# A change to a kernel

A Trainium2 kernel in Tile for eight cores. Each change is traced through the code before it is run; then its result is given, and at the end why.

## The inputs

From the reference program:

~~~python
D_MODEL = 1024
BATCH = 1
SEQ = 512
DEPTH = 1
D_MIX = D_MODEL
D_HG = D_MIX // 2
HG_HEAD_DIM = 128
HG_HEADS = D_HG // HG_HEAD_DIM
D_RG = D_MIX - D_HG
RG_BLOCKS = 8
RG_BLOCK_DIM = D_RG // RG_BLOCKS
RG_CONV_W = 4
RG_CONV_LEFT = RG_CONV_W // 2
RG_C = 8.0
D_FF = 2816
CHUNK = 64
EPS = 1e-6
N_MOD = 9
IN_COLS = 5 * D_HG + 2 * D_RG
kernel_name = "hymba_hgrn2_rglru_macaron_adaln"
~~~

The reference program's inputs, by name, type and shape, before any split over the cores:

~~~text
x: bfloat16 [1, 512, 1024]
c: bfloat16 [1, 1024]
w_ada: bfloat16 [1, 1024, 9216]
b_ada: bfloat16 [1, 9216]
ffn1_norm: bfloat16 [1, 1024]
ffn1_w1: bfloat16 [1, 1024, 2816]
ffn1_w3: bfloat16 [1, 1024, 2816]
ffn1_w2: bfloat16 [1, 2816, 1024]
mix_norm: bfloat16 [1, 1024]
w_in: bfloat16 [1, 1024, 3584]
hg_lb_fwd: bfloat16 [2, 512]
hg_lb_bwd: bfloat16 [2, 512]
hg_out_norm: bfloat16 [1, 128]
rg_conv_w: bfloat16 [1, 4, 512]
rg_conv_b: bfloat16 [1, 512]
rg_wa_fwd: bfloat16 [1, 8, 64, 64]
rg_ba_fwd: bfloat16 [1, 512]
rg_wx_fwd: bfloat16 [1, 8, 64, 64]
rg_bx_fwd: bfloat16 [1, 512]
rg_lam_fwd: bfloat16 [1, 512]
rg_wa_bwd: bfloat16 [1, 8, 64, 64]
rg_ba_bwd: bfloat16 [1, 512]
rg_wx_bwd: bfloat16 [1, 8, 64, 64]
rg_bx_bwd: bfloat16 [1, 512]
rg_lam_bwd: bfloat16 [1, 512]
w_out: bfloat16 [1, 1024, 1024]
ffn2_norm: bfloat16 [1, 1024]
ffn2_w1: bfloat16 [1, 1024, 2816]
ffn2_w3: bfloat16 [1, 1024, 2816]
ffn2_w2: bfloat16 [1, 2816, 1024]
final_norm: bfloat16 [1024]
~~~

## The kernel

This version passes the check below. Parts that the changes do not touch are left out, as marked.

~~~python
import numpy as np
import ml_dtypes
from concourse import mybir
import concourse.bass as bass
F32 = mybir.dt.float32
BF = mybir.dt.bfloat16
U8 = mybir.dt.uint8
AF = mybir.ActivationFunctionType
OP = mybir.AluOpType
ET = mybir.EngineType
G8 = [list(range(8))]
EPS = 1e-6
W8 = ("core_a", "core_b", "hbm")
NPBF = ml_dtypes.bfloat16
LV = 7
LNEXP = "natural_log_exp_and_others"
EXPTH = "exp_and_others"
SILUSET = "silu_and_others"
def input_shard_spec():
    s = {
        "x": (None, W8, None), "c": (None, W8), "w_ada": (None, W8, None),
        "ffn1_w1": (None, None, W8), "ffn1_w3": (None, None, W8), "ffn1_w2": (None, W8, None),
# ... lines 23 to 32 left out
def _tables():
    i = np.arange(128)
    u, t = i[:, None], i[None, :]
    X = u ^ t
    fl, ms = [], []
    s64, t64 = (i % 64)[:, None], np.arange(64)[None, :]
    X64 = s64 ^ t64
    for d in (0, 1):
# ... lines 41 to 56 left out
        for lv in range(LV - 1):
            m = 1 << lv
            strict = (s64 < t64) if d == 0 else (s64 > t64)
            mk.append((X64 >= m) & (X64 < 2 * m) & strict)
        mk.append(np.broadcast_to((i < 64)[:, None] if d == 0 else (i >= 64)[:, None], (128, 64)))
        ms.append(np.concatenate([c.astype(np.uint8) for c in mk], 1))
    return np.stack(fl).astype(NPBF), np.stack(ms)
def _static():
    i = np.arange(128)
    ident = (i[:, None] == i[None, :]).astype(np.float32)
    dup = ((i[:, None] % 64) == (i[None, :] % 64)).astype(np.float32)
    return np.concatenate([ident, dup, np.ones((128, 128), np.float32)], 1).astype(NPBF)
def kernel(tc, ins, outs):
    with tc.manual_schedule(engines={ET.Activation, ET.PE, ET.DVE, ET.SP, ET.Pool}):
        _body(tc, ins, outs)
def _body(tc, ins, outs):
    nc = tc.nc
    V, S, P, T, Q = nc.vector, nc.scalar, nc.gpsimd, nc.tensor, nc.sync
# ... lines 75 to 80 left out
    with (
        tc.sbuf_pool(name="sb", bufs=1) as sb,
        tc.sbuf_pool(name="wk", bufs=2) as wk,
        tc.psum_pool(name="psp", bufs=3) as psp,
        tc.psum_pool(name="pse", bufs=2) as pse,
        tc.psum_pool(name="pss", bufs=2) as pss_,
        tc.psum_pool(name="ps1", bufs=1) as ps1,
    ):
        ring = [0]
        def psum(name="p", dt=F32, shape=(128, 512), pool=None):
            if pool is None:
                pool = (psp, pse, pss_, psp, pse, pss_, psp)[ring[0] % 7]
                ring[0] += 1
            return pool.tile(list(shape), dt, name=name, tag="p")
        def warm(n, rhs, pool=None):
            d = psum("pw", pool=pool) if pool else ps1.tile([128, 512], F32, name="po")
            for _ in range(n):
                T.matmul(d[:], lhsT=rhs[:, 0:128], rhs=rhs, start=True, stop=True)
        kp = lambda ap: ap.rearrange("(k p) c -> p k c", p=128)
        rows = lambda ap: ap.rearrange("(j p) -> j p", p=128)
        zer = sb.tile([128, 512], BF, name="zer")
        st1 = sb.tile([32, 128], BF, name="st1")
        st2 = sb.tile([128, 128], BF, name="st2")
# ... lines 104 to 106 left out
        stat = sb.tile([128, 384], BF, name="stat")
        ident, dup, ones = stat[:, 0:128], stat[:, 128:256], stat[:, 256:384]
        xo = sb.tile([64, 1024], BF, name="xo")
        stc = sb.tile([1, 128], BF, name="stc")
        S.dma_start(out=stat[:], in_=stat_d[:, :])
        Q.dma_start(out=xo[:], in_=ins["x"][0])
        wadaA = sb.tile([128, 2048], BF, name="wadaA", tag="wg")
        Q.dma_start(out=wadaA[:], in_=ins["w_ada"][0, :, 0:2048])
        w1, w3, w2 = [None, None], [None, None], [None, None]
        def load_ffn(n, gate=None):
            f = "ffn%d_" % (n + 1)
            w1[n] = sb.tile([128, 8, 352], BF, name=f + "w1", tag="w1")
            w3[n] = sb.tile([128, 8, 352], BF, name=f + "w3", tag="w3")
            w2[n] = sb.tile([128, 3, 1024], BF, name=f + "w2", tag="w2")
# ... lines 121 to 123 left out
            r1, r3 = kp(ins[f + "w1"][0]), kp(ins[f + "w3"][0])
            for k in (slice(0, 1), slice(1, 3), slice(3, 4), slice(4, 8)) if n == 0 else (slice(0, 4), slice(4, 8)):
                if n == 0 and k.start == 3:
                    yield
# ... lines 128 to 137 left out
        def gate_load(eng, i, j):
            nm = "rg_%s_%s" % (("ba", "bx", "lam")[j], ("fwd", "bwd")[i])
            eng.dma_start(out=st2[37 + j:38 + j, 64 * i:64 * i + 64], in_=ins[nm][0:1, :])
        mhalf = sb.tile([128, 1], F32, name="mhalf")
        epst = sb.tile([128, 2], F32, name="epst")
        P.memset(mhalf[:], -0.5)
        P.memset(epst[:, 0:1], EPS)
        P.memset(epst[:, 1:2], 1e-18)
        P.dma_start(out=stc[:], in_=ins["c"][0:1, :])
        evA_ = sb.tile([128, 8, 16], F32, name="meA")
        xT = sb.tile([128, 8, 8, 64], BF, name="xT", tag="fe")
        with tc.collective(replica_groups=G8, shared_outs=[evA_[:], xT[:]], sems=5, stream="m") as cc:
# ... lines 150 to 156 left out
            def mods_mm(w, a, b, name, recv=True):
                n = b - a
                pm = psum("pm" + name)
                for j in range(n):
                    T.matmul(pm[:, j:j + 1], lhsT=w[:, (a + j) * 128:(a + j + 1) * 128], rhs=cs[:], start=True, stop=True)
                mine = sb.tile([128, n], F32, name="mm" + name)
                V.tensor_copy(mine[:], pm[:, 0:n])
                return mine, sb.tile([128, 8, n], F32, name="me" + name) if recv else None
            def mods_sum(m, ev, bias):
                V.tensor_reduce(m, ev[:].rearrange("p r j -> p j r"), mybir.AxisListType.X, OP.add)
                V.tensor_tensor(m, m, bias, OP.add)
            ssq = sb.tile([64, 2], F32, name="ssq")
            mse = sb.tile([64, 1], F32, name="mse")
            rst = sb.tile([64, 1], F32, name="rst")
            dg = sb.tile([64, 64], BF, name="dg")
            xnT = sb.tile([128, 8, 64], BF, name="xnT")
            S.preload_act_table_set(SILUSET)
            warm(8, zer[:])
            scr = wk.tile([64, 1024], BF, name="scr", tag="za")
# ... lines 176 to 179 left out
            V.scalar_tensor_tensor(mse[:], ssq[:, 0:1], 1024.0 * EPS, ssq[:, 1:2], OP.add, OP.add)
            P.tensor_tensor(rst[:], mse[:], mhalf[0:64, 0:1], OP.pow)
            P.dma_start(out=st2[24:32, :], in_=rows(ins["final_norm"]))
            P.dma_start(out=st2[32:33, :], in_=ins["hg_out_norm"][0:1, :])
            pst = psum("pstc", BF, (128, 1))
            T.transpose(pst[:], stc[:], ident[0:1, 0:1])
            cs = sb.tile([128, 1], BF, name="cs")
            S.activation(cs[:], pst[:], AF.Silu)
            V.tensor_scalar(dg[:], ident[0:64, 0:64], rst[:], 32.0, OP.mult, OP.mult)
            mineA, _ = mods_mm(wadaA, 0, 16, "a", False)
            px = [psum("px%d" % i, F32, (128, 256)) for i in range(2)]
            for k in range(8):
                T.matmul(px[k // 4][:, k % 4 * 64:k % 4 * 64 + 64], lhsT=xo[:, k * 128:(k + 1) * 128], rhs=dg[:], start=True, stop=True)
            p1 = psum("pst1", BF, (128, 32))
            T.transpose(p1[:], st1[:], ident[0:32, 0:32])
            v1 = sb.tile([128, 24], F32, name="v1")
            flx = xnT[:].rearrange("p d t -> p (d t)")
# ... lines 197 to 210 left out
        ga1 = sb.tile([128, 8], F32, name="ga1")
        evA = sb.tile([128, 16], F32, name="evA")
        mods_sum(evA[:], evA_, v1[:, 0:16])
        V.scalar_tensor_tensor(ga1[:], evA[:, 8:16], 1.0, v1[:, 16:24], OP.add, OP.mult)
        wa = sb.tile([128, 128], BF, name="wa")
        wx = sb.tile([128, 128], BF, name="wx")
        rxp = sb.tile([128, 516], BF, name="rxp")
        Vv = sb.tile([128, 4, 128], BF, name="Vv")
        V0 = sb.tile([128, 4, 128], BF, name="V0")
        V1 = sb.tile([128, 4, 128], BF, name="V1")
        f3 = sb.tile([128, 3, 512], BF, name="f3")
        Sin = sb.tile([128, 4, 128], BF, name="Sin")
# ... lines 223 to 228 left out
        wadaB = sb.tile([128, 3072], BF, name="wadaB", tag="wbig")
# ... lines 230 to 237 left out
        win = sb.tile([128, 8, 512], BF, name="win")
        winr = kp(ins["w_in"][0])
        Q.dma_start(out=win[:, :, 0:128], in_=winr[:, :, bass.ds(head * 128, 128)])
        tabs = sb.tile([128, ntab], BF, name="tabs")
        Q.dma_start(out=tabs[:], in_=tabs_d.rearrange("d p c -> p d c")[:, bass.ds(dr, 1), :].rearrange("p d c -> p (d c)"))
        msk = sb.tile([128, 8, 64], U8, name="msk")
# ... lines 244 to 247 left out
        wadaC = sb.tile([128, 4096], BF, name="wadaC", tag="hev2")
        def loads2(mine):
            V.tensor_copy(wadaC[0:1, 0:1], mine)
            Q.dma_start(out=wadaC[:], in_=ins["w_ada"][0, :, 5120:9216])
            Q.dma_start(out=win[:, :, 128:256], in_=winr[:, :, bass.ds(dr * 512 + head * 128 + 512, 128)])
            Q.dma_start(out=win[:, :, 384:448], in_=winr[:, :, bass.ds(pid * 64 + 3072 - dr * 512, 64)])
            Q.dma_start(out=win[:, :, 448:512], in_=winr[:, :, bass.ds(pid * 64 + 2560 + dr * 512, 64)])
        h1 = sb.tile([128, 8, 512], BF, name="h1", tag="hev")
        for k in range(8):
            xk = xT[:, k].rearrange("p r t -> p (r t)")
            if k % 3 == 1:
                S.activation(h1[:, k, :], xk, AF.Identity, scale=ga1[:, k:k + 1], bias=evA[:, k:k + 1])
            else:
                V.tensor_scalar(h1[:, k, :], xk, ga1[:, k:k + 1], evA[:, k:k + 1], OP.mult, OP.add)
        vdr = V.partition_id() % 2
        pdr = P.partition_id() % 2
        MT = [(0, 128), (128, 128), (256, 96)]
        PC = [(0, 2), (2, 4), (4, 6), (6, 7), (7, 8)]
        def ffn_up(n, rhs, ksplit, mid):
            hid = sb.tile([128, 3, 512], BF, name="hid%d" % n, tag="hid")
            acc = [(psum("pa"), psum("pb")) for _ in MT]
            def mm(mi, which, k):
                m0, mw = MT[mi]
                w = (w1, w3)[which][n]
                T.matmul(acc[mi][which][0:mw, :], lhsT=w[:, k, m0:m0 + mw], rhs=rhs(k), start=(k == 0), stop=(k == 7))
# ... lines 273 to 276 left out
            for mi, (m0, mw) in enumerate(MT):
# ... lines 278 to 281 left out
                sl = wk.tile([128, 512], BF, name="sl")
# ... lines 283 to 287 left out
        def residual(xold, sums, gate, ga, name, send, lag=2, filler=None, defer=None):
            xnew = sb.tile([128, 8, 64], F32, name="x" + name, tag="xres" + name[-1])
            xg = sb.tile([128, 8, 64], BF, name="xg" + name, tag="xg")
            sq = wk.tile([128, 8, 64], BF, name="sq")
            rr = sb.tile([128, 1, 64], BF, name="rr" + name)
            pss = ps1.tile([128, 64], F32, name="po")
            def ss(a, b):
                for d in range(a, b):
                    T.matmul(pss[:], lhsT=ones, rhs=sq[:, d, :], start=(d == 0), stop=(d == 7))
            late = []
            for a, b, pr in sums:
                if len(late) >= lag:
                    ss(*late.pop(0))
                late.append((a, b))
                if gate is None:
                    V.tensor_tensor(xnew[:, a:b, :], pr[:].rearrange("p (d t) -> p d t", t=64), xold[:, a:b, :], OP.add)
                else:
                    for d in range(a, b):
                        V.scalar_tensor_tensor(xnew[:, d, :], pr[:, (d - a) * 64:(d - a + 1) * 64], gate[:, d:d + 1],
                                               xold[:, d, :], OP.mult, OP.add)
                S.activation(sq[:, a:b], xnew[:, a:b, :], AF.Square)
                V.tensor_tensor(xg[:, a:b, :], xnew[:, a:b, :], ga[:, a:b].unsqueeze(2).broadcast_to([128, b - a, 64]), OP.mult)
                send(xg, a, b)
            def end():
# ... lines 312 to 315 left out
                ms = wk.tile([128, 64], F32, name="ms")
                S.activation(ms[:], pss[:], AF.Ln, scale=1.0 / 1024, bias=epst[:, 0:1])
                S.activation(rr[:, 0, :], ms[:], AF.Exp, scale=-0.5)
                send(rr, None, None)
                if filler:
                    sg_ = sb.tile([1, 1, 64], BF, name="sg_")
                    S.activation(sg_[:, 0, :], ms[0:1, :], AF.Exp, scale=0.5)
                    send(sg_, "rms", None)
                    filler[2]()
            if defer is not None:
                defer.append(end)
            else:
                end()
            return xnew, xg, rr
        class Gather:
            def __init__(self, name, pieces, tag):
                self.ev = sb.tile([128, 8, 8, 64], BF, name="hev" + name, tag=tag)
                self.er = sb.tile([128, 1, 8, 64], BF, name="her" + name)
                self.eg = sb.tile([1, 1, 8, 64], BF, name="heg" + name)
                self.pieces, self.incs = pieces, []
                self.outs = [self.ev[:], self.er[:], self.eg[:]]
                self.n = len(pieces) + 2
            def start(self, cc, sems):
                self.cc, self.sems = cc, sems
            def send(self, t, a, b):
                dst = self.er[:] if a is None else self.eg[:] if a == "rms" else self.ev[:, a:b]
                src = t[:] if b is None else t[:, a:b, :]
                inc = self.cc.remote_dma_broadcast_einops(dst, src, remote_sem=self.sems[len(self.incs)],
                                                          repeat="R p d t -> S p d R t")
                self.incs.append((inc, dst))
            @property
            def hv(self):
                return self.ev[:].rearrange("p d r t -> p d (r t)")
            def finish(self, part=slice(None)):
                for s_, (inc, dst) in list(zip(self.sems, self.incs))[part]:
                    self.cc.wait_inc(s_, inc, acquire=[dst])
                f = lambda ap: ap.rearrange("p d r t -> p d (r t)")
                return f(self.ev[:]), f(self.er[:])
        evC = sb.tile([128, 8, 32], F32, name="evC")
        def ffn_out(n, hid, xold, gate, ga, name, before, filler, gat):
            before()
            rcv = [sb.tile([128, 8, b - a, 64], BF, name="yrcv%d" % a, tag="yrcv%d" % a) for a, b in PC]
            snd = [sb.tile([128, b - a, 512], BF, name="ysnd%d" % a, tag="ysnd%d" % a) for a, b in PC]
            with tc.collective(replica_groups=G8, shared_outs=[r[:] for r in rcv] + gat.outs + [evC[:]], sems=len(PC) + gat.n + 1, stream="y") as cc:
                incs = []
                pys = {}
                gat.start(cc, cc.sems[len(PC):])
                def mm(dt, k):
                    if dt not in pys:
                        pys[dt] = psum("py")
                    mw = MT[k][1]
                    T.matmul(pys[dt][:], lhsT=w2[n][0:mw, k, dt * 128:(dt + 1) * 128], rhs=hid[0:mw, k, :],
                             start=(k == 0), stop=(k == 2))
# ... lines 369 to 371 left out
                for q, (a, b) in enumerate(PC):
                    for dt in range(a, b):
                        for k in range(2 if dt < 3 else 0, 3):
                            mm(dt, k)
                        py, to, sc_ = pys[dt], snd[q][:, dt - a, :], gate[:, dt:dt + 1]
                        if dt in (2, 4, 6, 7):
                            S.activation(to, py[:], AF.Copy, scale=sc_)
                        else:
                            V.tensor_scalar(to, py[:], sc_, None, OP.mult)
                    incs.append(cc.remote_dma_broadcast_einops(rcv[q][:], snd[q][:], remote_sem=cc.sems[q],
                                                               rearrange="R p d (S t) -> S p R d t"))
                    if q == 2:
                        mine, _ = mods_mm(wadaC, 0, 32, "c", False)
                        incC = cc.remote_dma_broadcast_einops(evC[:], mine[:], remote_sem=cc.sems[-1], repeat="R p f -> S p R f")
                for q in range(len(PC)):
                    cc.wait_inc(cc.sems[q], incs[q], acquire=[rcv[q][:]])
                cc.wait_inc(cc.sems[-1], incC, acquire=[evC[:]])
                def sums():
                    for q, (a, b) in enumerate(PC):
                        pr = psum("pr", F32, (128, (b - a) * 64), pool=pss_)
                        if q >= 2:
                            filler[0](q - 2)
                        for r in range(8):
                            T.matmul(pr[:], lhsT=ident, rhs=rcv[q][:, r].rearrange("p d t -> p (d t)"), start=(r == 0), stop=(r == 7))
                        yield a, b, pr
                xnew, xg, rr = residual(xold, sums(), None, ga, name, gat.send, filler=filler)
                return (xnew, xg, rr) + gat.finish(slice(1, None))
        def ffn_final(n, hv, rsb, bias, after, xold, gate, ga):
            hid = sb.tile([128, 3, 2, 256], BF, name="hid%d" % n, tag="hid")
            snd = [sb.tile([128, 8, 4, 32], BF, name="zsnd%d" % i, tag="ysnd%d" % (2 * i) if i < 3 else "zsnd3") for i in range(4)]
            rcv = [sb.tile([128, 8, 4, 32], BF, name="zrcv%d" % i, tag="yrcv%d" % (2 * i) if i < 3 else "zrcv3") for i in range(4)]
            fin = [sb.tile([128, 256], BF, name="fin%d" % s_) for s_ in range(2)]
            fe2 = sb.tile([128, 2, 8, 256], BF, name="fe2", tag="fe")
            fe = [fe2[:, s_] for s_ in range(2)]
            fr = sb.tile([128, 8, 1], F32, name="fr")
            rs = [sb.tile([128, 1], F32, name="rsf%d" % s_) for s_ in range(2)]
            xn = sb.tile([128, 4, 4, 32], F32, name="xn", tag="xn")
            xf = [sb.tile([128, 2, 32, 4], BF, name="xf%d" % s_) for s_ in range(2)]
            sq = [sb.tile([128, 2, 4, 32, 4], BF, name="sqf%d" % s_) for s_ in range(2)]
            half = lambda ap, s_: ap.rearrange("p (r s t) -> p s r t", s=2, t=32)[:, s_]
            xo_ = xold[:].rearrange("p (q c) (s t) -> p c s q t", c=2, s=2)
            gao = ga.rearrange("p (q c) -> p c q", c=2)
            acc, pys = {}, {}
            def up(s_, mi, which, ks):
                if (s_, mi, which) not in acc:
                    acc[s_, mi, which] = psum("pu", F32, (128, 256))
                m0, mw = MT[mi]
                w = (w1, w3)[which][n]
                for k in ks:
                    T.matmul(acc[s_, mi, which][0:mw, :], lhsT=w[:, k, m0:m0 + mw], rhs=half(hv[:, k, :], s_),
                             start=(k == 0), stop=(k == 7))
            def glu(s_, mi):
                mw = MT[mi][1]
                pa, pb = acc[s_, mi, 0], acc[s_, mi, 1]
                r_ = half(rsb, s_)[0:mw]
                v = lambda ap: ap.rearrange("p (r t) -> p r t", t=32)
                sl = wk.tile([128, 256], BF, name="sl")
                za = wk.tile([128, 256], F32, name="za", tag="za")
                zb = wk.tile([128, 256], BF, name="zb")
                V.tensor_tensor(v(za[0:mw]), v(pa[0:mw, :]), r_, OP.mult)
                S.activation(sl[0:mw], za[0:mw], AF.Silu, bias=bias[0:mw, mi:mi + 1])
                V.tensor_tensor(v(zb[0:mw]), v(pb[0:mw, :]), r_, OP.mult)
                V.scalar_tensor_tensor(hid[0:mw, mi, s_], zb[0:mw], bias[0:mw, 3 + mi:4 + mi], sl[0:mw], OP.add, OP.mult)
            for k in range(4):
                for mi in range(3):
                    for which in range(2):
                        up(0, mi, which, (k,))
                if k == 1:
                    after()
            for mi in range(3):
                for which in range(2):
                    up(0, mi, which, range(4, 8))
                glu(0, mi)
            for which in range(2):
                up(1, 0, which, range(8))
            glu(1, 0)
            yield
            with tc.collective(replica_groups=G8, shared_outs=[t[:] for t in rcv] + [fr[:]] + fe, sems=9, stream="y") as cc:
                incs, sems = {}, list(cc.sems)
                def bcast(key, dst, src, **kw):
                    sem = sems[len(incs)]
                    incs[key] = (sem, cc.remote_dma_broadcast_einops(dst, src, remote_sem=sem, **kw), dst)
                def arrive(*keys):
                    for key in keys:
                        sem, inc, dst = incs[key]
                        cc.wait_inc(sem, inc, acquire=[dst])
                def mm(s_, dt, k):
                    if (s_, dt) not in pys:
                        pys[s_, dt] = psum("py", F32, (128, 256))
                    mw = MT[k][1]
                    T.matmul(pys[s_, dt][:], lhsT=w2[n][0:mw, k, dt * 128:(dt + 1) * 128], rhs=hid[0:mw, k, s_],
                             start=(k == 0), stop=(k == 2))
                def down(i, pre):
                    s_, c = i // 2, i % 2
                    for q in range(4):
                        dt = q * 2 + c
                        for k in range(2 if q < pre else 0, 3):
                            mm(s_, dt, k)
                        to, pi = snd[i][:, :, q, :], pys[s_, dt][:].rearrange("p (r t) -> p r t", t=32)
                        if (q != 2 if i == 2 else q % 2):
                            S.activation(to, pi, AF.Copy, scale=gate[:, dt:dt + 1])
                        else:
                            V.tensor_scalar(to, pi, gate[:, dt:dt + 1], None, OP.mult)
                    bcast("y%d" % i, rcv[i][:], snd[i][:], rearrange="R p S q t -> S p R q t")
                def total(i):
                    s_, c = i // 2, i % 2
                    pr = psum("pr", F32, (128, 128), pool=pss_)
                    for r in range(8):
                        T.matmul(pr[:], lhsT=ident, rhs=rcv[i][:, r].rearrange("p q t -> p (q t)"), start=(r == 0), stop=(r == 7))
                    x_ = xn[:, i]
                    V.tensor_tensor(x_, pr[:].rearrange("p (q t) -> p q t", t=32), xo_[:, c, s_], OP.add)
                    V.tensor_tensor(xf[s_][:, c].rearrange("p t q -> p q t"), x_, gao[:, c].unsqueeze(2).broadcast_to([128, 4, 32]), OP.mult)
                def square(i):
                    s_, c = i // 2, i % 2
                    S.activation(sq[s_][:, c], xn[:, i].unsqueeze(3).broadcast_to([128, 4, 32, 4]), AF.Square)
                def turn(i):
                    pt = psum("pfin", BF, (128, 128), pool=psp)
                    T.transpose(pt[:], xf[i // 2][:, i % 2].rearrange("p t q -> p (t q)"), ident)
                    return pt
                def spread(i, pt):
                    s_, cs_ = i // 2, slice(i % 2 * 128, i % 2 * 128 + 128)
                    if s_ == 0:
                        S.activation(fin[s_][:, cs_], pt[:], AF.Copy, scale=rs[0][:])
                    else:
                        V.tensor_copy(fin[s_][:, cs_], pt[:])
                    bcast("f%d" % i, fe[s_][:, :, cs_], fin[s_][:, cs_], repeat="R p f -> S p R f")
                def norm(s_):
                    ps_ = psum("pq_", F32, (128, 1), pool=pse)
                    for c in range(2):
                        for q in range(4):
                            T.matmul(ps_[:], lhsT=sq[s_][:, c, q].rearrange("p t e -> p (t e)"), rhs=ones[:, 0:1],
                                     start=(c == 0 and q == 0), stop=(c == 1 and q == 3))
                    ms = wk.tile([128, 1], F32, name="ms1")
                    S.activation(ms[:], ps_[:], AF.Identity, scale=1.0 / 1024, bias=epst[:, 0:1])
                    P.tensor_tensor(rs[s_][:], ms[:], mhalf[:], OP.pow)
                ov = out[0].rearrange("(r s t) (q f) -> s (t q) r f", s=2, t=32, q=4)
                def store(s_, groups):
                    for r0, r1 in groups:
                        for r in range(r0, r1):
                            if s_ == 0:
                                pass
                            elif r % 4 != 3:
                                V.tensor_scalar(fe[s_][:, r, :], fe[s_][:, r, :], fr[:, r, :], None, OP.mult)
                            else:
                                S.activation(fe[s_][:, r, :], fe[s_][:, r, :], AF.Copy, scale=fr[:, r, :])
                        Q.dma_start(out=ov[s_][:, r0:r1, :], in_=fe[s_][:, r0:r1, :])
                down(0, 0)
                down(1, 0)
                up(1, 1, 0, range(8))
                arrive("y0", "y1")
                total(0)
                square(0)
                up(1, 1, 1, range(8))
                total(1)
                square(1)
                glu(1, 1)
                up(1, 2, 0, range(8))
                pt0, pt1 = turn(0), turn(1)
                norm(0)
                up(1, 2, 1, range(8))
                glu(1, 2)
                spread(0, pt0)
                spread(1, pt1)
                for dt in (0, 2, 4, 6):
                    mm(1, dt, 0)
                    mm(1, dt, 1)
                down(2, 4)
                down(3, 0)
                arrive("f0", "f1", "y2", "y3")
                store(0, ((0, 2), (2, 4), (4, 6), (6, 8)))
                total(2)
                square(2)
                total(3)
                square(3)
                spread(2, turn(2))
                spread(3, turn(3))
                norm(1)
                bcast("r1", fr[:], rs[1][:], repeat="R p f -> S p R f")
                arrive("f2", "f3", "r1")
                store(1, ((0, 2), (2, 8)))
        v2 = sb.tile([128, 120], F32, name="v2")
        xcur = sb.tile([128, 8, 64], F32, name="x0T", tag="xres0")
        hb = sb.tile([128, 2], F32, name="hb")
        gnh = sb.tile([128, 1], F32, name="gnh")
        lbd = sb.tile([128, 2], F32, name="lbd")
        cdiag = sb.tile([128, 4, 128], BF, name="cdiag")
        tb = lambda i, n=1: tabs[:, i * 128:(i + n) * 128]
        def mid():
            pxo = psum("pxo", BF, (128, 512))
            for k in range(8):
                T.transpose(pxo[:, k * 64:(k + 1) * 64], xo[:, k * 128:(k + 1) * 128], ident[0:64, 0:64])
            V.tensor_copy(xcur[:].rearrange("p d t -> p (d t)"), pxo[:])
            p2 = psum("pst2", BF, (128, 128))
            T.transpose(p2[:], st2[:], ident)
            V.tensor_copy(v2[:], p2[:, 0:120])
            V.tensor_scalar(hb[:], v2[:, 37:39], 0.5, None, OP.mult)
            V.tensor_scalar(gnh[:], v2[:, 32:33], 0.5, None, OP.mult)
            V.tensor_tensor(lbd[:], v2[:, 33:36:2], v2[:, 34:37:2], OP.subtract)
        mb1 = []
        def mid0():
            mine, ev = mods_mm(wadaB, 0, 24, "b")
            with tc.collective(replica_groups=G8, shared_outs=[ev[:]], sems=1, stream="mb") as cc:
                inc = cc.remote_dma_broadcast_einops(ev[:], mine[:], remote_sem=cc.sems[0], repeat="R p f -> S p R f")
                cc.wait_inc(cc.sems[0], inc, acquire=[ev[:]])
            mb1.append(ev)
            loads2(mine[0:1, 0:1])
        hid = ffn_up(0, lambda k: h1[:, k, :], 4, (mid0, mid))
        nlam = sb.tile([128, 1], F32, name="nlam")
        S.activation(nlam[:], v2[:, 39:40], AF.Softplus, scale=-1.0)
        S.preload_act_table_set(LNEXP)
        lbe_ = sb.tile([128, 2], F32, name="lbe_")
        S.activation(lbe_[:], lbd[:], AF.Exp)
        lbs = sb.tile([128, 2], F32, name="lbs")
        lb = sb.tile([128, 1], F32, name="lb")
        c2 = sb.tile([128, 2], F32, name="c2")
        nc4 = sb.tile([128, 1], F32, name="nc4")
        hsn = sb.tile([128, 2], F32, name="hsn")
        gm = sb.tile([128, 4, 8], F32, name="gm")
        rxm = sb.tile([128, 1], F32, name="rxm")
        cwm = sb.tile([128, 4], F32, name="cwm")
        evB = sb.tile([128, 56], F32, name="evB")
        def before_sums():
            mods_sum(evB[:, 0:24], mb1[0], v2[:, 64:88])
            V.tensor_scalar(gm[:, 3, :], evB[:, 0:8], 0.5, None, OP.mult)
            V.scalar_tensor_tensor(gm[:, 0, :], evB[:, 16:24], 1.0, v2[:, 8:16], OP.add, OP.mult)
            V.tensor_copy(sh23[:, 0, :], evB[:, 8:16])
        def params():
            V.tensor_scalar(lbe_[:], lbe_[:], 1.0, None, OP.add)
            V.reciprocal(lbs[:], lbe_[:])
            V.tensor_copy(lb[:], lbs[:, bass.ds(vdr, 1)])
            V.tensor_scalar(c2[:, 0:1], lb[:], -0.5, 0.5, OP.mult, OP.add)
            V.tensor_scalar(c2[:, 1:2], lb[:], -0.25, 0.25, OP.mult, OP.add)
            V.tensor_scalar(nc4[:], lb[:], 0.25, -0.25, OP.mult, OP.add)
            V.tensor_copy(rxm[:], tabs[:, 1408:1409])
            V.tensor_scalar(cwm[:], v2[:, 40:44], rxm[:], None, OP.mult)
            for j in range(4):
                V.tensor_scalar(cdiag[:, j, :], dup, cwm[:, j:j + 1], None, OP.mult)
        def params2():
            V.tensor_scalar(hsn[:, 0:1], nlam[:, 0:1], -4.0, None, OP.mult)
            V.tensor_scalar(hsn[:, 1:2], nlam[:, 0:1], 4.0, None, OP.mult)
        def params3():
            for h in (4, 2, 1):
                P.tensor_tensor(evC[:, 0:h], evC[:, 0:h], evC[:, h:2 * h], OP.add)
            P.tensor_tensor(evB[:, 24:56], evC[:, 0], v2[:, 88:120], OP.add)
            P.tensor_scalar(gm[:, 1, :], evB[:, 40:48], 1.0, None, OP.add)
            P.tensor_tensor(gm[:, 1, :], gm[:, 1, :], v2[:, 16:24], OP.mult)
            P.tensor_scalar(gm[:, 2, :], evB[:, 48:56], 0.5, None, OP.mult)
            P.tensor_copy(sh23[:, 1, :], evB[:, 32:40])
        sh23 = sb.tile([128, 2, 8], BF, name="sh23")
        brow = sb.tile([1, 128], BF, name="brow")
        fb = sb.tile([128, 3], F32, name="fb")
        pfb = [None]
        PJ = [("pf", 128), ("prg", 384), ("pq", 0)]
        def shift_mm(i):
            if pfb[0] is None:
                pfb[0] = psum("pfb", F32, (128, 3), pool=pse)
            c0 = PJ[i][1]
            for k in range(8):
                T.matmul(pfb[0][:, i:i + 1], lhsT=win[:, k, c0:c0 + 128], rhs=sh23[:, 0, k:k + 1], start=(k == 0), stop=(k == 7))
        pjs = {}
        def pj(i, k):
            nm, c0 = PJ[i]
            if i not in pjs:
                pjs[i] = psum(nm, pool=psp)
            T.matmul(pjs[i][:], lhsT=win[:, k, c0:c0 + 128], rhs=g2.hv[:, k, :], start=(k == 0), stop=(k == 7))
        def early():
            g2.finish(slice(0, 1))
            for i in range(3):
                pj(i, 0)
        def late_ops():
            V.tensor_scalar(fb[:, 0:1], pfb[0][:, 0:1], 0.5, None, OP.mult)
            V.tensor_copy(fb[:, 1:3], pfb[0][:, 1:3])
            params()
            params2()
            params3()
        g2 = Gather("2", PC, "hev")
        xcur, xg, rr, hv, er = ffn_out(0, hid, xcur, gm[:, 3, :], gm[:, 0, :], "1", before_sums, (shift_mm, early, late_ops), g2)
        RS = er[:, 0, :]
        SG = g2.eg[:].rearrange("p d r t -> p (d r t)")
        S.preload_act_table_set(EXPTH)
        ho = sb.tile([128, 8, 64], BF, name="ho")
        P.tensor_tensor(ho[:], xg[:], rr[:, 0:1, :].broadcast_to([128, 8, 64]), OP.mult)
        P.tensor_tensor(ho[:], ho[:], sh23[:, 0, :].unsqueeze(2).broadcast_to([128, 8, 64]), OP.add)
        wout = sb.tile([128, 8, 1024], BF, name="wout", tag="wbig")
        def proj(c0, name):
            pp = psum(name)
            for k in range(8):
                T.matmul(pp[:], lhsT=win[:, k, c0:c0 + 128], rhs=hv[:, k, :], start=(k == 0), stop=(k == 7))
            return pp
        flat = lambda t: t[:].rearrange("p c v -> p (c v)")
        osnd = [sb.tile([128, 512], BF, name="osnd%d" % i) for i in range(2)]
        rc = [sb.tile([128, 8, 64], BF, name="orcv%d" % i) for i in range(2)]
        g3 = Gather("3", [(0, 1), (1, 2), (2, 4), (4, 6), (6, 8)], "hev2")
        with tc.collective(replica_groups=G8, shared_outs=[r[:] for r in rc] + g3.outs, sems=2 + g3.n, stream="o") as cc:
            incs = {}
            g3.start(cc, cc.sems[2:])
            def send(i):
                incs[i] = cc.remote_dma_broadcast_einops(rc[i][:], osnd[i][:], remote_sem=cc.sems[i],
                                                         rearrange="R p (S t) -> S p R t")
            def expo(lv):
                pe = psum("pe", pool=pse)
                for c in range(4):
                    T.matmul(pe[:, c * 128:(c + 1) * 128], lhsT=lg[:, c, :], rhs=tb(lv), start=True, stop=True)
                E = sb.tile([128, 512], BF, name="E%d" % lv)
                S.activation(E[:], pe[:], AF.Exp)
                return E
            def scores(get_k, get_q, cross):
                pS = psum("pS", F32, (128, 256), pool=pss_)
                for c in range(4):
                    for h in range(2):
                        g = 1 - h if cross else h
                        ks = slice(c * 128 + h * 64, c * 128 + h * 64 + 64)
                        qs = slice(c * 128 + g * 64, c * 128 + g * 64 + 64)
                        T.matmul(pS[h * 64:(h + 1) * 64, c * 64:(c + 1) * 64], lhsT=get_k[:, ks], rhs=get_q[:, qs],
                                 start=True, stop=True)
                return pS
            mb = lambda i: msk[:, i, :].unsqueeze(1).broadcast_to([128, 4, 64])
            p3 = lambda p: p[:].rearrange("p (c t) -> p c t", t=64)
            qk = sb.tile([128, 3, 512], BF, name="qk")
            qT, kT = qk[:, 0, :], qk[:, 1, :]
            A = sb.tile([128, 2, 4, 64], BF, name="A")
            EE, MM, SS = {}, {}, {}
            def mk(lv, eng=V, dr_=None):
                m = 1 << lv
                MM[lv] = sb.tile([128, 512], BF, name="M%d" % lv)
                win2 = lambda t: t[:].rearrange("p a t -> p (a t)")[:, bass.ds((1 - (vdr if dr_ is None else dr_)) * 512, 1024)]
                for h in range(2):
                    v = lambda t: t.rearrange("p (b h i) -> p b h i", h=2, i=m)[:, :, h, :]
                    half = slice(h * 512, (h + 1) * 512)
                    e = EE[lv][:] if lv else win2(f3)[:, half]
                    eng.tensor_tensor(v(MM[lv][:]), v(e), v(win2(qk)[:, half]), OP.mult)
            def sc(lv):
                SS[lv] = scores(MM[lv], MM[lv], lv == 6)
            def put(lv):
                if lv == 6:
                    V.tensor_tensor(A[:, 1], p3(SS[lv]), mb(7), OP.mult)
                else:
                    V.copy_predicated(A[:, 0], mb(lv + 1), p3(SS[lv]))
            for k in range(1, 8):
# ... lines 711 to 716 left out
            zf = sb.tile([128, 512], F32, name="zf", tag="t1")
            V.tensor_tensor(zf[:], pf[:], RS, OP.mult)
            fth = sb.tile([128, 512], F32, name="fth", tag="t2")
            S.activation(fth[:], zf[:], AF.Tanh, scale=0.5, bias=fb[:, 0:1])
            wg = sb.tile([128, 8, 512], BF, name="wg", tag="wg")
            for w in (win[:, :, 256:384], wg, wout):
# ... lines 723 to 728 left out
            for _ in loads2_:
                pass
            S.preload_act_table_set(LNEXP)
            f1 = sb.tile([128, 512], F32, name="f1", tag="t3")
            V.tensor_scalar(f1[:], fth[:], 1.0, 1e-18, OP.add, OP.max)
            lgT = sb.tile([128, 512], BF, name="lgT")
            S.activation(lgT[:], f1[:], AF.Ln, scale=c2[:, 0:1], bias=lb[:])
            S.preload_act_table_set(EXPTH)
            P.tensor_scalar(f3[:, 0, :], f1[:], c2[:, 0:1], lb[:], OP.mult, OP.add)
            P.tensor_copy(f3[:, 2, :], f3[:, 0, :])
            zr = sb.tile([128, 512], BF, name="zr")
# ... lines 740 to 742 left out
            gx2 = sb.tile([128, 512], F32, name="gx2")
# ... lines 744 to 746 left out
            P.tensor_tensor(gx2[:], gx2[:], gx, OP.mult)
            plg = psum("plg", BF, (128, 512), pool=psp)
            for j in range(4):
                T.transpose(plg[:, j * 128:(j + 1) * 128], lgT[:, j * 128:(j + 1) * 128], ident)
            lg = sb.tile([128, 4, 128], BF, name="lg")
            V.tensor_copy(flat(lg), plg[:])
            zq = sb.tile([128, 512], BF, name="zq")
            V.tensor_tensor(zq[:], pq[:], RS, OP.mult)
            V.tensor_scalar(zq[:], zq[:], fb[:, 2:3], None, OP.add)
            V.tensor_tensor(kT, kT, RS, OP.mult)
            pc = psum("pc", pool=psp)
            for j in range(4):
                T.matmul(pc[:], lhsT=cdiag[:, j, :], rhs=rxp[:, j:j + 512], start=(j == 0), stop=(j == 3))
            xc = sb.tile([128, 512], BF, name="xc")
            S.activation(xc[0:64, :], pc[0:64, :], AF.Identity, bias=v2[0:64, 44:45])
            S.activation(xc[64:128, ::-1], pc[64:128, :], AF.Identity, bias=v2[64:128, 44:45])
            qth = sb.tile([128, 512], BF, name="qth")
            S.activation(qth[:], zq[:], AF.Tanh, scale=0.5)
            EE[6] = expo(6)
            pbv = psum("pbv", F32, (1, 128), pool=pss_)
            for k in range(8):
                T.matmul(pbv[:], lhsT=sh23[:, 0, k:k + 1], rhs=win[:, k, 256:384], start=(k == 0), stop=(k == 7))
            V.tensor_copy(brow[:], pbv[:])
            pR = psum("pR", pool=pss_)
            T.matmul(pR[:], lhsT=tb(8), rhs=flat(lg), start=True, stop=True)
            pv = ps1.tile([128, 512], F32, name="po")
            def values(c):
                for k in range(8):
                    T.matmul(pv[:, c * 128:(c + 1) * 128], lhsT=hv[:, k, c * 128:(c + 1) * 128], rhs=win[:, k, 256:384],
                             start=(k == 0), stop=False)
                T.matmul(pv[:, c * 128:(c + 1) * 128], lhsT=SG[:, c * 128:(c + 1) * 128], rhs=brow[:], start=False, stop=True)
            V.scalar_tensor_tensor(qk[:, 0, :], qth[:], 1.0, zq[:], OP.add, OP.mult)
            V.tensor_copy(qk[:, 2, :], qk[:, 0, :])
            mk(0, P, pdr)
            pr_ = psum("pr_", pool=psp)
            T.matmul(pr_[:], lhsT=wa[:], rhs=xc[:], start=True, stop=True)
            pi_ = psum("pi_", pool=psp)
            T.matmul(pi_[:], lhsT=wx[:], rhs=xc[:], start=True, stop=True)
            tr = sb.tile([128, 512], F32, name="tr", tag="t2")
            S.activation(tr[:], pr_[:], AF.Tanh, scale=0.5, bias=hb[:, 0:1])
            ti = sb.tile([128, 512], BF, name="ti")
            S.activation(ti[:], pi_[:], AF.Tanh, scale=0.5, bias=hb[:, 1:2])
            eR = sb.tile([128, 512], BF, name="eR")
            S.activation(eR[:], pR[:], AF.Exp)
            values(0)
            mk(6)
            S0 = scores(kT, qT, False)
            V.tensor_tensor(A[:, 0], p3(S0), mb(0), OP.mult)
            EE[5] = expo(5)
            pk = psum("pk", BF, (128, 512), pool=psp)
            for j in range(4):
                T.transpose(pk[:, j * 128:(j + 1) * 128], kT[:, j * 128:(j + 1) * 128], ident)
            sc(6)
            values(1)
            put(6)
            kh = sb.tile([128, 4, 128], BF, name="kh")
            V.tensor_tensor(flat(kh), eR[:], pk[:], OP.mult)
            gth = sb.tile([128, 512], F32, name="gth", tag="t1")
            S.activation(gth[:], gx2[:], AF.Tanh, scale=0.7978845608028654)
            gel = sb.tile([128, 512], BF, name="gel")
            aa = sb.tile([128, 512], F32, name="aa", tag="t3")
            S.activation(aa[:], tr[:], AF.Exp, scale=hsn[:, 0:1], bias=hsn[:, 0:1])
            a2 = sb.tile([128, 512], F32, name="a2")
            P.tensor_tensor(a2[:], aa[:], aa[:], OP.mult)
# ... lines 811 to 815 left out
            ix = sb.tile([128, 512], BF, name="ix")
# ... lines 817 to 823 left out
            EE[3] = expo(3)
            pgo = psum("pgo", F32, (128, 256), pool=psp)
            for h in range(4):
                for k in range(8):
# ... lines 828 to 830 left out
            th_ = sb.tile([128, 512], F32, name="th_")
            S.activation(th_[:], tr[:], AF.Tanh, scale=hsn[:, 1:2], bias=hsn[:, 1:2])
            gth2 = sb.tile([128, 256], F32, name="gth2")
            S.activation(gth2[:], pgo[:], AF.Tanh, scale=0.5)
            S.preload_act_table_set(LNEXP)
            pU = psum("pU", pool=psp)
            for c in range(4):
                T.matmul(pU[:, c * 128:(c + 1) * 128], lhsT=kh[:, c, :], rhs=Vv[:, c, :], start=True, stop=True)
            pU3 = pU[:].rearrange("p (c v) -> p c v", v=128)
            pD = ps1.tile([128, 4], F32, name="po")
# ... lines 841 to 843 left out
            D = sb.tile([128, 4], F32, name="D")
            S.activation(D[:], pD[:], AF.Exp)
            ppys = [pdr * (3 - 2 * i) + i for i in range(4)]
            phys = [vdr * (3 - 2 * i) + i for i in range(4)]
            Sst = sb.tile([128, 3, 128], F32, name="Sst")
# ... lines 849 to 851 left out
            EE[2] = expo(2)
            warm(3, zer[:], pse)
            S.activation(a2[:], a2[:], AF.Ln, scale=0.25, bias=epst[:, 1:2])
            sq_ = sb.tile([128, 512], BF, name="sq_")
            S.activation(sq_[:], a2[:], AF.Exp, scale=0.5)
            P.tensor_scalar(gth[:], gth[:], 1.0, None, OP.add)
            V.tensor_copy(Sst[:, 0:1, :], pU3[:, bass.ds(phys[0], 1), :])
# ... lines 859 to 866 left out
            EC = expo(7)
# ... lines 868 to 871 left out
            uu = sb.tile([128, 512], BF, name="uu")
# ... lines 873 to 878 left out
            hh = sb.tile([128, 512], BF, name="hh")
            V.tensor_tensor_scan(hh[:], aa[:], uu[:], 0.0, OP.mult, OP.add)
            ph = psum("ph", pool=psp)
            T.matmul(ph[:], lhsT=tb(9), rhs=hh[:], start=True, stop=False)
            T.matmul(ph[:], lhsT=tb(10), rhs=hh[:, ::-1], start=False, stop=True)
            Qh = sb.tile([128, 512], BF, name="Qh")
# ... lines 885 to 888 left out
            sg = sb.tile([128, 4, 64], F32, name="sg")
            V.scalar_tensor_tensor(sg[:].rearrange("p h t -> p (h t)"), gth2[:], 1.0, pgo[:], OP.add, OP.mult)
            r5 = [r[:].rearrange("p (h e) t -> p h e t", e=2) for r in rc]
            om = sb.tile([128, 2, 4, 64], BF, name="om")
            po = ps1.tile([128, 512], F32, name="po")
            for c in range(4):
                c0 = c * 128
                t0, t1 = slice(c0, c0 + 64), slice(c0 + 64, c0 + 128)
                T.matmul(po[:, c0:c0 + 128], lhsT=Sin[:, c, :], rhs=Qh[:, c0:c0 + 128], start=True, stop=False)
                T.matmul(po[:, t0], lhsT=V0[:, c, :], rhs=A[:, 0, c, :], start=False, stop=False)
                T.matmul(po[:, t0], lhsT=V1[:, c, :], rhs=A[:, 1, c, :], start=False, stop=False)
                T.matmul(po[:, t1], lhsT=V1[:, c, :], rhs=A[:, 0, c, :], start=False, stop=False)
                T.matmul(po[:, t1], lhsT=V0[:, c, :], rhs=A[:, 1, c, :], start=False, stop=True)
            S.copy(osnd[0][:], po[:])
            send(0)
            pb3 = psum("pb3", F32, (128, 6), pool=psp)
            def shift3(w):
                for mi, (m0, mw) in enumerate(MT):
                    for k in range(8):
                        T.matmul(pb3[0:mw, w * 3 + mi:w * 3 + mi + 1], lhsT=(w1, w3)[w][1][:, k, m0:m0 + mw], rhs=sh23[:, 1, k:k + 1],
                                 start=(k == 0), stop=(k == 7))
            shift3(0)
            shift3(1)
            b3 = sb.tile([128, 6], F32, name="b3")
# ... lines 913 to 921 left out
            so = sb.tile([128, 4, 64], BF, name="so")
# ... lines 923 to 927 left out
            def wo(dt, half):
                for k in range(half * 4, half * 4 + 4):
                    r_ = og[:, k, :] if k < 4 else om[:, 1, k - 4, :]
                    T.matmul(pyo[dt // 2][:, dt % 2 * 64:dt % 2 * 64 + 64], lhsT=wout[:, k, dt * 128:(dt + 1) * 128], rhs=r_,
                             start=False, stop=(dt % 2 == 1 and half == 0 and k == 3))
            for dt in range(5):
                wo(dt, 1)
            pso = psum("pso", F32, (128, 256), pool=psp)
            T.matmul(pso[:], lhsT=ones, rhs=so[:].rearrange("p h t -> p (h t)"), start=True, stop=True)
            for dt in range(5, 8):
                wo(dt, 1)
            mo = sb.tile([128, 256], F32, name="mo")
            S.activation(mo[:], pso[:], AF.Ln, scale=1.0 / 128, bias=epst[:, 0:1])
            ro = sb.tile([128, 256], F32, name="ro")
            S.activation(ro[:], mo[:], AF.Exp, scale=-0.5)
            og = sb.tile([128, 4, 64], BF, name="og")
            V.tensor_tensor(og[:], sg[:], ro[:].rearrange("p (h t) -> p h t", t=64), OP.mult)
            warm(3, zer[:], psp)
            after = []
            def mix_sums():
                for q in range(4):
                    wo(2 * q, 0)
                    wo(2 * q + 1, 0)
                    if q == 0:
                        yield 0, 1, pyo[0][:, 0:64]
                        yield 1, 2, pyo[0][:, 64:128]
                    else:
                        yield 2 * q, 2 * q + 2, pyo[q]
            xcur, _, _ = residual(xcur, mix_sums(), evB[:, 24:32], gm[:, 1, :], "2", g3.send, lag=6, defer=after)
            warm(3, zer[:], psp)
            hv3, _ = g3.finish(slice(0, 5))
            def rest():
                after[0]()
                S.preload_act_table_set(SILUSET)
                g3.finish(slice(5, 6))
            last = ffn_final(1, hv3, g3.er[:, 0].rearrange("p r t -> p (r t)"), b3, rest, xcur, gm[:, 2, :], v2[:, 24:32])
# ... lines 964 to 967 left out
~~~

## The check

Each version is built for the chip and then run in the instruction-level simulator with its race detector on. The run must end, and the outputs must be finite and agree with the reference within bounds. A version can fail by a data race, a semaphore race, a deadlock, NaN or inf, wrong values, a read of memory that it has not written, or a refusal by the build. The simulator fills memory that was never written with NaN and refuses most reads of bytes that still belong to an earlier tile. Tile gives a tile its slot at its first write; tiles of one tag take their slots in the order in which the code first writes them, while other ready work may be reordered; a deadlock over slots is found when the kernel is built.

## Change 1, to the kernel above

~~~diff
--- before.py
+++ after.py
@@ -475,11 +475,20 @@
                     bcast("y%d" % i, rcv[i][:], snd[i][:], rearrange="R p S q t -> S p R q t")
                 def total(i):
                     s_, c = i // 2, i % 2
-                    pr = psum("pr", F32, (128, 128), pool=pss_)
-                    for r in range(8):
-                        T.matmul(pr[:], lhsT=ident, rhs=rcv[i][:, r].rearrange("p q t -> p (q t)"), start=(r == 0), stop=(r == 7))
+                    if s_ == 0:
+                        rv = rcv[i][:].rearrange("p r q t -> p r (q t)")
+                        a4 = sb.tile([128, 4, 128], F32, name="a4_%d" % i, tag="t%d" % (i + 1))
+                        P.tensor_tensor(a4[:], rv[:, 0:4], rv[:, 4:8], OP.add)
+                        P.tensor_tensor(a4[:, 0:2], a4[:, 0:2], a4[:, 2:4], OP.add)
+                        P.tensor_tensor(a4[:, 0], a4[:, 0], a4[:, 1], OP.add)
+                        pr = a4[:, 0]
+                    else:
+                        pr = psum("pr", F32, (128, 128), pool=pss_)
+                        for r in range(8):
+                            T.matmul(pr[:], lhsT=ident, rhs=rcv[i][:, r].rearrange("p q t -> p (q t)"), start=(r == 0), stop=(r == 7))
+                        pr = pr[:]
                     x_ = xn[:, i]
-                    V.tensor_tensor(x_, pr[:].rearrange("p (q t) -> p q t", t=32), xo_[:, c, s_], OP.add)
+                    V.tensor_tensor(x_, pr.rearrange("p (q t) -> p q t", t=32), xo_[:, c, s_], OP.add)
                     V.tensor_tensor(xf[s_][:, c].rearrange("p t q -> p q t"), x_, gao[:, c].unsqueeze(2).broadcast_to([128, 4, 32]), OP.mult)
                 def square(i):
                     s_, c = i // 2, i % 2
@@ -502,8 +511,12 @@
                             T.matmul(ps_[:], lhsT=sq[s_][:, c, q].rearrange("p t e -> p (t e)"), rhs=ones[:, 0:1],
                                      start=(c == 0 and q == 0), stop=(c == 1 and q == 3))
                     ms = wk.tile([128, 1], F32, name="ms1")
-                    S.activation(ms[:], ps_[:], AF.Identity, scale=1.0 / 1024, bias=epst[:, 0:1])
-                    P.tensor_tensor(rs[s_][:], ms[:], mhalf[:], OP.pow)
+                    if s_ == 0:
+                        S.activation(ms[:], ps_[:], AF.Identity, scale=1.0 / 1024, bias=epst[:, 0:1])
+                        P.tensor_tensor(rs[s_][:], ms[:], mhalf[:], OP.pow)
+                    else:
+                        S.activation(ms[:], ps_[:], AF.Ln, scale=1.0 / 1024, bias=epst[:, 0:1])
+                        S.activation(rs[s_][:], ms[:], AF.Exp, scale=-0.5)
                 ov = out[0].rearrange("(r s t) (q f) -> s (t q) r f", s=2, t=32, q=4)
                 def store(s_, groups):
                     for r0, r1 in groups:
@@ -519,31 +532,32 @@
                 down(1, 0)
                 up(1, 1, 0, range(8))
                 arrive("y0", "y1")
+                up(1, 1, 1, range(8))
+                glu(1, 1)
                 total(0)
                 square(0)
-                up(1, 1, 1, range(8))
+                up(1, 2, 0, range(8))
+                up(1, 2, 1, range(8))
+                glu(1, 2)
                 total(1)
                 square(1)
-                glu(1, 1)
-                up(1, 2, 0, range(8))
-                pt0, pt1 = turn(0), turn(1)
-                norm(0)
-                up(1, 2, 1, range(8))
-                glu(1, 2)
-                spread(0, pt0)
-                spread(1, pt1)
                 for dt in (0, 2, 4, 6):
                     mm(1, dt, 0)
                     mm(1, dt, 1)
+                pt0, pt1 = turn(0), turn(1)
+                norm(0)
                 down(2, 4)
+                spread(0, pt0)
+                spread(1, pt1)
                 down(3, 0)
+                S.preload_act_table_set(LNEXP)
                 arrive("f0", "f1", "y2", "y3")
                 store(0, ((0, 2), (2, 4), (4, 6), (6, 8)))
                 total(2)
                 square(2)
+                spread(2, turn(2))
                 total(3)
                 square(3)
-                spread(2, turn(2))
                 spread(3, turn(3))
                 norm(1)
                 bcast("r1", fr[:], rs[1][:], repeat="R p f -> S p R f")
~~~

### Trace

1. Hunks in order.
- `total`: for s_==0 the PSUM sum becomes three `P.tensor_tensor` adds into `a4` (F32 [128,4,128], tags `t1`, `t2`). s_==1 keeps its `pss_` tile.
- `norm`: s_==1 uses `AF.Ln` then `AF.Exp` in place of `OP.pow`.
- Schedule: `up(1,1,1)`, `glu(1,1)`, `up(1,2,*)` and `glu(1,2)` move around the totals. The loop `mm(1, dt, 0)`, `mm(1, dt, 1)` now stands before `turn(0), turn(1)` and `norm(0)`, with `down(2, 4)` after them and the spreads after that.
- `S.preload_act_table_set(LNEXP)` is added before `arrive("f0", "f1", "y2", "y3")`; `spread(2, turn(2))` moves ahead of `total(3)`.

2. `a4` shapes. `rcv[i]` is [128,8,4,32], so `rv` is [128,8,128]. `rv[:, 0:4]` and `rv[:, 4:8]` are [128,4,128], matching `a4[:]`. The next add covers blocks 0:2 and 2:4, the last 0 and 1. All eight ranks enter once. The operands are in SBUF, so the Trainium skill's rule that GpSimd cannot touch PSUM is kept. Both in-place adds write exactly their first input's elements.

3. Does `a4` read early or land on live bytes? `arrive("y0", "y1")` precedes `total(0)` and acquires both receive buffers. Tag `t1` last held `gth`, and `t2` last held `tr`; their printed readers belong to the mixer section, before this code. The size is 4*128*4 = 2048 bytes, equal to [128,512] F32, so those slots do not grow. Dependencies between the Pool adds are tracked as accesses to `a4`, so they get their waits.

4. `pr` in `total`: the first branch gives the AP `a4[:, 0]`, the other `pr[:]`. The common line calls `pr.rearrange`, valid on both. `x_` is written by V before `square(i)` reads it.

5. `norm(1)`: `ms` is [128,1] F32, Ln(ps/1024 + EPS), then Exp(-0.5 * ms), the inverse square root that pow gave. The argument is positive. `LNEXP` holds both functions, and the preload follows the last Silu in `glu(1, 2)`. The values stay sound.

6. PSUM slots next. Capacities: psp 3, pse 2, pss_ 2. Calls without a pool follow `(psp, pse, pss_, psp, pse, pss_, psp)[ring[0] % 7]`. In `ffn_final` these calls number u0..u5 (first half's ups), u6, u7 (`up(1,0,*)`), u8..u11 (`down(0)`), u12..u15 (`down(1)`), u16, u17 (`up(1,1,*)`), u18, u19 (`up(1,2,*)`), u20..u23 (the `mm` loop), u24..u27 (`down(3)`).

7. What frees u20..u23? `mm(1, dt, 0)` and `mm(1, dt, 1)` leave each sum open. With `pre` = 4, `down(2, 4)` runs `range(2, 3)`, so k=2 and the evacuation of all four tiles are there. Between now stand two `psum("pfin", ..., pool=psp)` and one `psum("pq_", ..., pool=pse)`. `tc.manual_schedule` names PE, so PE is taken to follow code order: no k=2 matmul starts before `norm(0)`.

8. Can the turns be freed earlier? `pt0` and `pt1` are read only by `spread`, coded after `down(2, 4)`. With s_==0 the read is `S.activation(..., scale=rs[0][:])`, so it also needs `norm(0)`. The peak is therefore u20..u23 plus two psp and one pse, all open at once.

9. The peak for each phase of u20 (ring value mod 7), counting the four held:
- 0: p,e,s,p gives psp 2+2 = 4 > 3.
- 1: e,s,p,e gives psp 1+2 = 3, pse 2+1 = 3 > 2.
- 2: s,p,e,s gives psp 3, pse 2, pss_ 2: it fits.
- 3: p,e,s,p gives psp 4.
- 4: e,s,p,p gives psp 4.
- 5: s,p,p,e gives psp 4.
- 6: p,p,e,s gives psp 4.
Six phases of seven stop PE for ever: `turn(1)` or `norm(0)` wants a slot whose holder is evacuated only after a later PE instruction.

10. Which phase applies? Visible unpooled calls: `pstc` 1, `pma` 1, `px` 2, `pst1` 1 give 5. `ffn_up` adds 6, `mid0` 1, `pxo` and `pst2` 2, giving 14. `ffn_out` adds eight `py` and the `"c"` mods tile, giving 23. The printed mixer calls name their pools. `proj` is defined without a printed call. So u0 is at 23 and u20 at 43, and 43 % 7 = 1. `pyo` is created in left-out lines; four unpooled tiles would give 47 % 7 = 5. Other left-out lines could shift the count too, and no guess is made at them. Both of these values overflow; only phase 2 does not.

11. Was the former order exposed? There `spread(0, pt0)` and `spread(1, pt1)` came before the `mm` loop, with `norm(0)` earlier still. Even where u18, u19 and the turns crowded psp, S could run the Silu from u18 alone and then the spread, freeing `pt0` before u19 was needed. The moved loop removes that escape: V and S in `down(2, 4)` now need k=2 matmuls behind the blocked PE instruction.

12. Remaining moves. `spread(2, turn(2))` before `total(3)` takes one psp tile, read by V with `tensor_copy`, and the four rank sums were already received by `arrive(..., "y2", "y3")`. Semaphore assignment uses `len(incs)` in issue order: y0, y1, f0, f1, y2, y3, f2, f3, r1, hence indices 0 to 8, within `sems=9`. f0 and f1 are sent after `down(2, 4)`, which itself sends y2; the order becomes y0, y1, y2, f0, f1, y3, and each key keeps its own semaphore.

13. Weighing: arithmetic, tables, receives and semaphores close. The held partial sums against `pfin` and `pq_` do not close on the visible count: at phase 1 `norm(0)` needs a third pse slot. The forecast is a slot deadlock, found when the kernel is built, with the uncertainty resting on unpooled calls in left-out lines.

Verdict before the run: it deadlocks (chance of passing: 17 in 100).

### Result

The version deadlocked.

~~~text
concourse.bass_interp.DeadlockException: Deadlock detected!
Tile pfin_1582 (needed by I-1583, InstMatmult from kernel.py::498) is waiting for a slot of tag 'p' of pool 'psp' (bufs=3); all of that tag's slots are held by pfin_1580, py_1571, py_1574.
If the tiles on a line above must be live at the same time, raise bufs= for their tag or give some of them another tag.
Core 0, ins I-1585, InstMatmult from kernel.py::511 deadlocked waiting for instruction I-1583, InstMatmult from kernel.py::498 to start in instruction I-1585
Core 0, ins I-1586, InstMatmult from kernel.py::511 deadlocked waiting for instruction I-1585, InstMatmult from kernel.py::511 to start in instruction I-1586
Core 0, ins I-1587, InstMatmult from kernel.py::511 deadlocked waiting for instruction I-1586, InstMatmult from kernel.py::511 to start in instruction I-1587
Core 0, ins I-1594, InstActivation from kernel.py::515 deadlocked waiting for instruction I-1592, InstMatmult from kernel.py::511 to complete in instruction I-1594
Core 0, ins I-1595, InstTensorTensor from kernel.py::516 deadlocked waiting for instruction I-1594, InstActivation from /o
~~~

## Trying a fix

Step 9 found it, its phase 5: `py_1571` and `py_1574` are u21 and u22, `pfin_1580` is `pt0`, and `pfin_1582` is `pt1`. The repair can free one psp slot before `turn(1)`; opening only dt 0 and 2 keeps the early sums and the new order.

~~~diff
--- before.py
+++ after.py
@@ -542,10 +542,10 @@
                 total(1)
                 square(1)
-                for dt in (0, 2, 4, 6):
+                for dt in (0, 2):
                     mm(1, dt, 0)
                     mm(1, dt, 1)
                 pt0, pt1 = turn(0), turn(1)
                 norm(0)
-                down(2, 4)
+                down(2, 2)
                 spread(0, pt0)
                 spread(1, pt1)
~~~

At phase 5 the loop opens one pss_ and one psp tile, so both `pfin` tiles fit beside u21 and `pq_` fits in pse. `down(2, 2)` evacuates u21 before u22 takes psp, and computes all three k for dt 4 and 6. The sums stay complete. The remaining risk is a fault hidden behind the deadlock, in the Pool adds on tags t1 and t2 or in the new send order; the printed code shows none. Chance of passing: 82 in 100.

The patched version passed the check.

The patched version passed in the simulator, and was not run on a chip. The patch cures the fault: `psp` then holds u21 and the two `pfin`. It gives up part of the change: the k=0 and k=1 matmuls of dt 4 and 6 return behind `norm(0)`, so "keeps the early sums" is true of two of the four. Putting the loop and then `down(2, 4)` behind both spreads, as in the code before the change, should also mend it, but was not run. Phase 5 is borne out by the message. The patch depends on that phase: at phase 6 u20 and u21 would both lie in `psp`, and `turn(1)` would again find no slot.

## Why change 1 failed

The deciding rule comes from the code and the message: an open sum keeps its slot until its last matmul and its reader are done, and an in-order PE cannot reach that matmul past an instruction that waits for the slot. Before the change both spreads stood ahead of the loop, so at this ring position the two turns shared `psp` with u18 alone, whose readers did not wait for later PE work.

On a chip. The build stops while the instructions are being ordered, so no program exists and nothing reaches a chip.

The trace in hindsight. Steps 7 to 9 decided it: partial sums held across the turns, with phase 5 at four `psp` tiles.

Step 13's forecast of a slot deadlock is right, and "at phase 1 `norm(0)` needs a third pse slot" follows from step 9, but the run was not at phase 1: it stopped one instruction group earlier, at the second turn.

Step 10 is false in "u0 is at 23 and u20 at 43", so the 1 that follows is not the phase of the run; the holders fit 47 % 7 = 5, its alternative. The first count took in no unpooled tile from the left-out lines of `pyo`; the result fits four of them.

Step 12's "already received" is false: `arrive` only declares the counts and holds no engine; this core's later accesses to the acquired buffers wait for them. Its "four rank sums" is false too: `total(2)` and `total(3)` each add eight rank slices.

The result bears out step 7's assumption that PE keeps code order. The pass of the patched version shows no second fault in the Pool adds, the table switch or the send order.

To carry over. When partial sums are moved ahead of other PSUM users on an in-order PE, count per pool every tile still open until its last matmul and reader, at the ring position of the run. Check whether each reader stands behind the instruction that wants the slot.
